# A change to a kernel

A Trainium2 kernel in raw Bass. Each change is traced through the code before it is run; then its result is given, and at the end why.

## The inputs

From the reference program:

~~~python
D_MODEL = 1024
BATCH = 1
SEQ = 512
DEPTH = 2
N_A_LAYERS = DEPTH // 2
N_B_LAYERS = DEPTH - N_A_LAYERS
D_FF = 4 * D_MODEL
NORM_EPS = 1e-6
NEG = -1e30
DIFF_HEAD_DIM = 64
DIFF_HEADS = D_MODEL // (2 * DIFF_HEAD_DIM)
Q_BLOCK = 128
REL_BUCKETS = 32
REL_MAX_DIST = 128
REL_HEADS = 2 * DIFF_HEADS
NSA_HEAD_DIM = 64
NSA_HEADS = D_MODEL // NSA_HEAD_DIM
NSA_KV_HEADS = 4
NSA_GROUP = NSA_HEADS // NSA_KV_HEADS
CMP_LEN = 32
CMP_STRIDE = 16
CMP_HIDDEN = 256
SLC_LEN = 64
SLC_TOPK = 16
SLC_FORCED_LOCAL = 2
FORCE_BONUS = 1e4
WINDOW = 512
NSA_Q_BLOCK = 32
NSA_IN_COLS = NSA_HEADS * NSA_HEAD_DIM + 3 * NSA_HEADS
KV_COLS = 6 * NSA_KV_HEADS * NSA_HEAD_DIM
DEPTH_2 = 1
D_MIX = D_MODEL
SSD_WIDTH = D_MIX // 2
SSD_HEAD_DIM = 64
SSD_HEADS = SSD_WIDTH // SSD_HEAD_DIM
SSD_GROUPS = 2
SSD_STATE = 128
SSD_CONV = 4
SSD_CHUNK = 128
ATTN_WIDTH = D_MIX // 4
ATTN_HEAD_DIM = 64
ATTN_HEADS = ATTN_WIDTH // ATTN_HEAD_DIM
ATTN_BLOCK = 128
CONV_KERNEL = 31
N_EXPERT_GROUPS = 4
def setup_inputs(seed=0):
    out = dict(first_inputs(seed))
    for name, value in second_inputs(seed + 1).items():
        if name != "x":
            out[name + "_2"] = value
    return out
def setup_inputs(seed=0):
    import zlib
    import numpy as np
    out = dict(_drawn_inputs(seed))
    spreads = {}
    factors = {'attn_norm': 4.241,
     'a_subln': 5.806,
     'kv_ada_b': 6.801,
     'kv_norm': 8.0,
     'cmp_pos': 4.323,
     'norm_mix_g_2': 5.763,
     'ssd_conv_b_2': 6.833,
     'ssd_d_2': 64.0,
     'ssd_norm_g_2': 8.0,
     'fox_f_bias_2': 48.872,
     'fox_norm_g_2': 8.0,
     'cm_conv_b_2': 8.0,
     'cm_ln_g_2': 8.0,
     'cm_ln_b_2': 8.0,
     'norm_ffn_g_2': 5.463,
     'b_router_group_2': 8.0,
     'b_router_expert_2': 8.0,
     'final_norm_g_2': 8.287}
    for name, (base, spread) in spreads.items():
        noise = np.random.default_rng([zlib.crc32(name.encode()), seed]).standard_normal(out[name].shape)
        drawn = base * np.exp(spread * noise) if base else spread * noise
        out[name] = __import__('jax').numpy.asarray(drawn.astype(out[name].dtype))
    for name, factor in factors.items():
        out[name] = (out[name] * factor).astype(out[name].dtype)
    return out
~~~

## The kernel

This version passes the check below. Parts that the changes do not touch are left out, as marked.

~~~python
import math
from contextlib import ExitStack
import numpy as np
import concourse.bass as bass
from concourse import mybir
F32 = mybir.dt.float32
I32 = mybir.dt.int32
U32 = mybir.dt.uint32
ACT = mybir.ActivationFunctionType
ALU = mybir.AluOpType
AX = mybir.AxisListType
P = 128
T = 512
NT = T // P
D = 1024
KT = D // P
CH = 4096
RING = 4
# ... lines 19 to 24 left out
BUCKETS, MAX_DIST = 32, 128
NSA_G, NSA_R = 4, 4
# ... lines 27 to 39 left out
STREAM = {}
def stream_plan():
    at = 0
# ... lines 43 to 51 left out
    at = 0
# ... lines 53 to 67 left out
    at = 0
# ... lines 69 to 76 left out
class Chain:
    def __init__(self, eng, sem, base=0):
        self.eng, self.sem, self.base, self.n = eng, sem, base, 0
    def link(self, ins):
        self.n += 1
        ins.then_inc(self.sem, 1)
        self.eng.wait_ge(self.sem, self.base + self.n)
    def round(self, it, per_round, start=0):
        self.base, self.n = start + it * per_round, 0
# ... lines 86 to 92 left out
    def sem(self, name):
        s = self.stack.enter_context(self.nc.semaphore(name))
        self.sems.append(s)
        return s
# ... lines 97 to 102 left out
    at, n = VEC[name]
    return m.vec[0:rows, at:at + n]
def con(m, name, rows=P):
    at, n = CON[name]
    return m.con[0:rows, at:at + n]
def ring_chunk(m, n):
    return m.ring[:, n % RING, :], m.full[n % RING], 16 * (n // RING + 1)
def load_stream(m, sp, n0, n1):
    first, count = STREAM["nsa"]
    for a, z, source, shift, width in ((0, first, m.stream, 0, CH), (first, first + count, m.d_nsa, first, 1024),
                                       (first + count, N_STREAM, m.stream, count, CH)):
# ... lines 114 to 132 left out
    at, n = STREAM[name]
    load_stream(m, sp, at + RING, at + n + RING)
def accumulate_ada(m, dve, ch, chunk, cvec, acc, width):
    w = chunk[:, 0:8 * width].rearrange("p (k n) -> p k n", k=8)
    ch.link(dve.tensor_scalar(acc, w[:, 0, :], cvec[:, 0:1], None, ALU.mult))
    for k in range(1, 7):
        ch.link(dve.scalar_tensor_tensor(acc, w[:, k, :], cvec[:, k:k + 1], acc, ALU.mult, ALU.add))
    return dve.scalar_tensor_tensor(acc, w[:, 7, :], cvec[:, 7:8], acc, ALU.mult, ALU.add)
def sum_rows(m, pe, acc, out, tiles):
    for j in range(tiles):
        last = pe.matmul(out[:, j:j + 1], acc[:, j * P:(j + 1) * P], m.ones[:, 0:1],
                         start=True, stop=True)
    return last
def phase_start(nc, m):
    at, n = STREAM["ada_a"]
    with Phase(nc) as ph:
        sem = ph.sem
        small, consts, xin, sig, chn, acc_ready, row_sum, mod_done, bias_mm, bias_sb, lamc, sqd, summed, rooted, inverse = (
# ... lines 151 to 154 left out
        acc = m.big[:, 0:1024].rearrange("p (b n) -> p b n", b=2)
        lamt = m.big[:, 11000:11000 + 256]
        with nc.Block(no_gpsimd_drain=True) as block:
# ... lines 158 to 185 left out
            def _(dve):
# ... lines 187 to 205 left out
                for i in range(n):
                    chunk, full, v = ring_chunk(m, at + i)
# ... lines 208 to 249 left out
def inverse_rms_rows(m, pe_done, n, dve, c1, st, sums, width, asked, rooted):
    dve.wait_ge(pe_done, n)
    if len(sums.shape) > len(st.shape):
        c1.link(dve.tensor_reduce(st, sums, AX.X, ALU.add))
        sums = st
    dve.tensor_scalar(st, sums, 1.0 / width, EPS, ALU.mult, ALU.add).then_inc(asked, 1)
    dve.wait_ge(rooted, 1)
    c1.link(dve.reciprocal(st, st))
def diagonal(m, dve, out, st):
    return dve.tensor_tensor(out.rearrange("p (i q) -> p i q", i=NT), con(m, "ident")[:, None, :].to_broadcast([P, NT, P]),
                             st[:, :, None].to_broadcast([P, NT, P]), ALU.mult)
def square_sums(m, pe, sq, out):
    for i in range(NT):
        last = pe.matmul(out[:, i:i + 1], sq[:, i * P:(i + 1) * P], m.ones[:, 0:1], start=True, stop=True)
    return last
class Squares:
    def __init__(self, m, first):
# ... lines 267 to 279 stand in the diff
        dve.wait_ge(freed, j - 1)
    dve.tensor_tensor(sq.acc, sq.acc, sq.at(j), ALU.add).then_inc(freed, 1)
def sum_squares(m, pe, out, parts):
    for i in range(NT):
        for j, (sq, factor) in enumerate(parts):
            ins = pe.matmul(out[:, i:i + 1], sq[:, i * P:(i + 1) * P], factor[:, 0:1], start=(j == 0),
                            stop=(j == len(parts) - 1))
    return ins
def spread_rows(m, pe, out, st):
    for i in range(NT):
        ins = pe.matmul(out[:, i * P:(i + 1) * P], st[:, i:i + 1].to_broadcast([P, P]), con(m, "ident"),
                        start=True, stop=True)
    return ins
def keep_busy(m, pe, bank, n):
    for _ in range(n):
        pe.matmul(m.ps[:, bank, 0:P], con(m, "ident"), con(m, "ident"), start=True, stop=True)
# ... lines 296 to 309 left out
def phase_diff(nc, m):
    at, _ = STREAM["diff"]
# ... lines 312 to 320 left out
    oT = m.oT
    sq = take(9472, 1024).rearrange("p (s t) -> p s t", s=2)
    acc = take(13568, 1024).rearrange("p (s n) -> p s n", s=2)
# ... lines 324 to 327 left out
    width = [512, 384, 384]
# ... lines 329 to 334 left out
    with Phase(nc) as ph:
        sem = ph.sem
# ... lines 337 to 342 left out
        with nc.Block(no_gpsimd_drain=True) as block:
# ... lines 344 to 357 left out
            def _(pe):
# ... lines 359 to 435 left out
                half = KT // 2
# ... lines 437 to 583 left out
def phase_residual(nc, m, name, actT, gate, gains, parts=(), silu=()):
    at, n = STREAM[name]
    sq = Squares(m, 0)
    with Phase(nc) as ph:
        sem = ph.sem
        mm, added, sqd, freed, summed, whole, rooted, inverse = (sem(x) for x in (
# ... lines 590 to 595 left out
        with nc.Block(no_gpsimd_drain=True) as block:
# ... lines 597 to 603 left out
            def _(pe):
                for c in range(2):
                    chunk, full, v = ring_chunk(m, at + c)
# ... lines 607 to 653 left out
            def _(dve):
# ... lines 655 to 657 left out
                                             ALU.mult, ALU.mult).then_inc(normed, 1)
                for j, (gain, scale) in enumerate(gains):
                    dve.scalar_tensor_tensor(m.gain[:, 8 * j:8 * j + 8], scale, 1.0, gain, ALU.add, ALU.mult)
                for j in range(8):
                    if j >= 2:
                        add_squares(dve, sq, j - 1, sqd, freed)
                    dve.wait_ge(mm, j + 1)
                    dve.scalar_tensor_tensor(m.xT[:, j, :], m.ps[:, j, :], gate[:, j:j + 1], m.xT[:, j, :],
                                             ALU.mult, ALU.add).then_inc(added, 1)
                dve.wait_ge(summed, 1)
                dve.tensor_reduce(m.st[:, 0:NT], m.ps[:, 0, 0:2 * NT].rearrange("p (j i) -> p i j", j=2), AX.X, ALU.add
                                  ).then_inc(whole, 1)
                dve.wait_ge(rooted, 1)
                dve.reciprocal(m.st[:, 0:NT], m.st[:, 0:NT]).then_inc(inverse, 1)
def phase_mlp(nc, m, name1, name2, shift, gate, cvec, mod_out, mod_bias, width, gains, inner=None):
# ... lines 673 to 696 stand in the diff
            def _(pool):
                if not fills:
                    return
                pool.memset(m.zero[:], 0.0).then_inc(zeroed, 1)
                pool.wait_ge(zeroed, 1)
                for h in range(2):
                    pool.dma_start(m.d_yt[:, h * T:(h + 1) * T].rearrange("(b p) n -> p b n", p=P),
                                   m.zero[:, None, :].to_broadcast([P, 2 * NT, T])).then_inc(m.zfill, 16)
            @block.sync
            def _(sp):
# ... lines 707 to 795 stand in the diff
                    pe.wait_ge(sqd, 8)
                    sum_squares(m, pe, m.ps[:, 1, NT:2 * NT], [(sq1.last, m.ones)]).then_inc(summed, 1)
                else:
                    pe.wait_ge(freed2, 6)
                    sum_squares(m, pe, m.ps[:, 1, 0:NT], [(sq2.acc, m.ones), (sq1.acc, m.eps)])
                    sum_squares(m, pe, m.ps[:, 2, 0:NT], [(sq1.acc, m.ones)])
                    pe.wait_ge(sqd, 8)
                    pe.wait_ge(sqd2, 8)
                    sum_squares(m, pe, m.ps[:, 1, NT:2 * NT], [(sq2.last, m.ones), (sq1.last, m.eps)]).then_inc(summed, 1)
                    sum_squares(m, pe, m.ps[:, 2, NT:2 * NT], [(sq1.last, m.ones)]).then_inc(summed, 1)
                keep_busy(m, pe, 3, 3)
                pe.wait_ge(inverse, 1)
# ... lines 808 to 818 stand in the diff
                if inner is not None:
                    act.wait_ge(whole, 2)
                    act.activation(m.st[:, NT:2 * NT], m.st[:, NT:2 * NT], ACT.Sqrt, bias=m.eps[:, 0:1], scale=1.0 / D
                                   ).then_inc(rooted, 1)
# ... lines 823 to 852 stand in the diff
                    ins = dve.scalar_tensor_tensor(g, scale, 1.0, gain, ALU.add, ALU.mult)
                    if inner is not None:
                        c1.link(ins)
                        dve.tensor_tensor(g, g, inner, ALU.mult)
                halves = lambda b: m.ps[:, b, 0:2 * NT].rearrange("p (j i) -> p i j", j=2)
                dve.wait_ge(summed, 1)
                dve.tensor_reduce(m.st[:, 0:NT], halves(1), AX.X, ALU.add).then_inc(whole, 1)
                if inner is not None:
                    dve.wait_ge(summed, 2)
                    dve.tensor_reduce(m.st[:, NT:2 * NT], halves(2), AX.X, ALU.add).then_inc(whole, 1)
                dve.wait_ge(rooted, 1)
                dve.reciprocal(m.st[:, 0:NT], m.st[:, 0:NT]).then_inc(inverse, 1)
                if inner is not None:
                    dve.wait_ge(rooted, 2)
                    dve.reciprocal(m.st[:, NT:2 * NT], m.st[:, NT:2 * NT])
def phase_cmp(nc, m):
    at, _ = STREAM["cmp"]
# ... lines 870 to 873 left out
    hid = b[:, 12288:12800].rearrange("p (s h g n) -> p s h g n", s=2, h=2, g=NSA_G)
    hkv = m.hkv
    with Phase(nc) as ph:
        sem = ph.sem
        kv, split, posd, fc, zeroed, act1, kc, vc, gl, done, hs, h_ok = (sem(s) for s in (
# ... lines 879 to 887 left out
        with nc.Block(no_gpsimd_drain=True) as block:
# ... lines 889 to 897 left out
            def _(pe):
                chunk, full, v = ring_chunk(m, at)
# ... lines 900 to 918 left out
                for s in range(2):
                    chunk, full, v = ring_chunk(m, at + 1 + s)
# ... lines 921 to 977 left out
def phase_nsa(nc, m):
    at, _ = STREAM["nsa"]
# ... lines 980 to 988 left out
    slot = lambda j: m.ring[:, (at + j) % RING, 1024:1024 + 2560].rearrange("p (h n) -> p h n", h=2)
# ... lines 990 to 1000 left out
    width = [512, 384, 384]
# ... lines 1002 to 1006 left out
    bank = lambda i, h: 2 * (i % 2) + h
# ... lines 1008 to 1010 left out
    with Phase(nc) as ph:
        sem = ph.sem
# ... lines 1013 to 1019 left out
        with nc.Block(no_gpsimd_drain=True) as block:
# ... lines 1021 to 1222 left out
            def _(dve):
# ... lines 1224 to 1243 left out
                def scale(n):
# ... lines 1245 to 1298 left out
    at = 0
# ... lines 1300 to 1307 left out
    at, n = MIX[name]
    return m.big[:, at:at + n]
def phase_mix(nc, m):
    at, _ = STREAM["mix"]
# ... lines 1312 to 1352 left out
    width = [512, 384, 384]
# ... lines 1354 to 1358 left out
    steps = [(g, c) for g in range(2) for c in range(NT)]
    early = lambda n: sum(1 for g, c in steps[:n + 1] if c < NT - 1)
    late = lambda n: sum(1 for g, c in steps[:n + 1] if c)
    with Phase(nc) as ph:
        sem = ph.sem
        (hs, h_ok, x_spread, vrows, dtf_in, vread, tile_in, ev_a, u_in, padded, conv, sig, ready, expd, summed, ac, decayed,
         chn) = (sem(s) for s in (
            "hs", "h_ok", "x_spread", "vrows", "dtf_in", "vread", "tile_in", "ev_a", "u_in", "padded", "conv", "sig", "ready",
# ... lines 1367 to 1369 left out
        nbs, nbc, score, biased, fexp, inv, scaled, tr, tr_a, tr_d, pv, o_sb = (sem(s) for s in (
            "nbs", "nbc", "score", "biased", "fexp", "inv", "scaled", "tr", "tr_a", "tr_d", "pv", "o_sb"))
        tz, zd, zo, mean_in, cent, sqd, paired, stat, rooted = (sem(s) for s in (
            "tz", "zd", "zo", "mean_in", "cent", "sqd", "paired", "stat", "rooted"))
# ... lines 1374 to 1437 left out
                def outputs(n):
                    g, c = steps[n]
                    pe.wait_ge(mready, n + 1)
                    if n == 0:
                        pe.wait_ge(ev_a, 10)
                    if n == NT:
                        pe.wait_ge(fin, 2)
                    if c:
                        pe.wait_ge(cpr, late(n))
                        pe.wait_ge(stn, early(n - 1))
                    for r2 in range(2):
                        for part in range(2 if c else 1):
                            for r in (2 * r2, 2 * r2 + 1):
                                o = 64 * (r % 2)
                                lhs = prev[:, g, r * HD:(r + 1) * HD] if part else xdt[:, n % 2, r * HD:(r + 1) * HD]
                                rhs = hn(er[:, n % 2, :])[:, r, :] if part else hn(dm[:, n % 2, :])[:, r, :]
                                last = pe.matmul(m.ps[o:o + 64, 2 + r2, c * P:(c + 1) * P], lhs, rhs,
                                                 start=(part == 0), stop=(part == 1 or c == 0))
                    last.then_inc(yd, 1)
# ... lines 1457 to 1921 left out
    at = [0]
# ... lines 1923 to 1937 left out
    first = take(NT)
# ... lines 1939 to 1955 left out
        sem = ph.sem
        tr, ev, logit, chn, eg, expd, marked, counted, base_in, prefix, slotted, ordered, hs, h_ok = (
            sem(x) for x in ("tr", "ev", "logit", "chn", "eg", "expd", "marked", "counted", "base_in", "prefix",
                             "slotted", "ordered", "hs", "h_ok"))
        picked, compared, ranked, placed, xpick, xa, zeroed = (sem(x) for x in (
            "picked", "compared", "ranked", "placed", "xpick", "xa", "zeroed"))
# ... lines 1962 to 2179 left out
    hid = two(12288, 512)
# ... lines 2181 to 2184 left out
    last = BLOCKS - 1
    yrows = [bufs[j].rearrange("p (i n) -> p i n", i=NT) for j in range(2)]
    with Phase(nc) as ph:
        sem = ph.sem
        xtr, xa, xd, g_ok, u_ok, sil, hid_ok, htr, ht_ok, dn, ya, yb = (sem(x) for x in (
            "xtr", "xa", "xd", "g_ok", "u_ok", "sil", "hid_ok", "htr", "ht_ok", "dn", "ya", "yb"))
        turned, kept, spread_ok, loose, placed, joined = (sem(x) for x in (
            "turned", "kept", "spread_ok", "loose", "placed", "joined"))
# ... lines 2193 to 2231 left out
                def product(kind, t, outs, left, k, width):
                    own = weights(kind, t)
                    for c, out in enumerate(outs):
                        for h, i in enumerate(own):
                            a, z = (0, P) if len(own) == 1 else (64 * h, 64 * h + 64)
                            ins = pe.matmul(out[a:z, :], left[:, k * P + a:k * P + z],
                                            bufs[i % WBUF][:, k * width + c * 512:k * width + (c + 1) * 512],
                                            start=(k == 0), stop=(k == (KT if width == 512 else 4) - 1))
                    return ins
# ... lines 2241 to 2318 left out
                def product(t):
                    s = t % 2
                    dve.wait_ge(u_ok, t + 1)
                    dve.wait_ge(sil, t + 1)
                    dve.tensor_tensor(hid[:, s, :], hid[:, s, :], m.ps[:, 3 + 2 * s, :], ALU.mult).then_inc(hid_ok, 1)
# ... lines 2324 to 2368 left out
    return pool.indirect_dma_start(out, None, m.d_xt, bass.IndirectOffsetOnAxis(ap=m.idx[:, place:place + 1], axis=0),
                                   bounds_check=T - 1, oob_is_err=False)
def gate_rows(m):
    at = CON["tri_ones"][0]
# ... lines 2373 to 2383 left out
        self.squared, self.rooted, self.inverse, self.ready = (sem(x) for x in ("squared", "rooted", "inverse", "ready"))
# ... lines 2385 to 2387 left out
    def squares(self, act, joined, before):
        m = self.m
        for i in range(NT):
            act.wait_ge(joined, before + NT + i + 1)
            act.activation(m.tmp[:, D:2 * D].rearrange("p (k q) -> p k q", k=KT), token_rows(m, i), ACT.Square,
                           accum_out=m.st[:, i:i + 1]).then_inc(self.squared, 1)
            act.wait_ge(self.squared, i + 1)
            act.activation(m.st[:, i:i + 1], m.st[:, i:i + 1], ACT.Sqrt, bias=m.eps[:, 0:1], scale=1.0 / D
                           ).then_inc(self.rooted, 1)
# ... lines 2397 to 2414 left out
    xt, hid, ht, spread = b[:, 14336:15360], b[:, 12288:12800], b[:, 13312:13824], m.tmp[:, 0:T]
    ident = con(m, "ident")
    with Phase(nc) as ph:
        sem = ph.sem
        xtr, xa, xd, g_ok, u_ok, sil, hid_ok, htr, ht_ok, dn, ya, yb, xin, spread_ok, loose, joined = (sem(s) for s in (
            "xtr", "xa", "xd", "g_ok", "u_ok", "sil", "hid_ok", "htr", "ht_ok", "dn", "ya", "yb", "xin", "spread_ok",
            "loose", "joined"))
# ... lines 2422 to 2523 left out
def build(nc, A, out=None, upto=99, debug=None):
# ... lines 2525 to 2535 left out
    with ExitStack() as ctx:
        sb = lambda name, shape, dt=F32: ctx.enter_context(nc.sbuf_tensor(name, shape, dt))
        m.xT = sb("xT", [P, KT, T])
        m.hT = sb("hT", [P, KT, T])
        m.ring = sb("ring", [P, RING, CH])
        m.big = sb("big", [P, 16384])
        m.tmp = sb("tmp", [P, 2048])
        m.rs = sb("rs", [P, T])
# ... lines 2544 to 2555 left out
        m.oT = sb("oT", [P, KT, T])
# ... lines 2557 to 2562 left out
        m.xin = [ctx.enter_context(nc.semaphore(f"xin{j}")) for j in range(2)]
# ... lines 2564 to 2571 left out
        m.order = sb("order", [P, EXPERTS], I32)
# ... lines 2573 to 2581 left out
        m.ps = ctx.enter_context(nc.psum_tensor("ps", [P, 8, 512], F32))
        m.full = [ctx.enter_context(nc.semaphore(f"full{i}")) for i in range(RING)]
        m.free = [ctx.enter_context(nc.semaphore(f"free{i}")) for i in range(RING)]
        steps = [
            lambda: phase_start(nc, m),
            lambda: phase_diff(nc, m),
            lambda: phase_residual(nc, m, "out_a", m.oT, m.mod0[:, 16:24], [(fl(m, "mlp_norm0"), m.mod0[:, 32:40])],
                                   [(k, m.sub[:]) for k in range(KT)]),
            lambda: phase_mlp(nc, m, "mlp1_a", "mlp2_a", m.mod0[:, 24:32], m.mod0[:, 40:48], m.cact, m.mod1,
# ... lines 2591 to 2613 left out
def chunks(w, width=512):
# ... lines 2615 to 2628 left out
    I = {k: np.asarray(v) for k, v in I.items()}
# ... lines 2630 to 2660 left out
        at, n = VEC[name]
# ... lines 2662 to 2698 left out
        at, n = CON[name]
# ... lines 2700 to 2711 left out
    half = BUCKETS // 2
# ... lines 2713 to 2747 left out
~~~

## The check

Each version is built for the chip and then run in the instruction-level simulator with its race detector on. The run must end, and the outputs must be finite and agree with the reference within bounds. A version can fail by a data race, a semaphore race, a deadlock, NaN or inf, wrong values, a read of memory that it has not written, or a refusal by the build. The simulator fills memory that was never written with NaN and refuses most reads of bytes that still belong to an earlier tile.

## Change 1, to the kernel above

~~~diff
--- before.py
+++ after.py
@@ -267,13 +267,14 @@
         self.acc = m.hT[:, first + 2, :]
         self.last = m.hT[:, first + 1, :]
         self.at = lambda j: self.acc if j == 0 else m.hT[:, first + j % 2, :]
-def square_rows(m, act, sq, scale, j, freed, sqd):
+def square_rows(m, act, sq, scale, j, freed, sqd, tile=None):
+    f = j if tile is None else tile
     if j >= 3:
         act.wait_ge(freed, j - 2)
     if scale is None:
-        act.activation(sq.at(j), m.xT[:, j, :], ACT.Square).then_inc(sqd, 1)
+        act.activation(sq.at(j), m.xT[:, f, :], ACT.Square).then_inc(sqd, 1)
     else:
-        act.activation(sq.at(j), m.xT[:, j, :], ACT.Square, scale=scale[:, j:j + 1]).then_inc(sqd, 1)
+        act.activation(sq.at(j), m.xT[:, f, :], ACT.Square, scale=scale[:, f:f + 1]).then_inc(sqd, 1)
 def add_squares(dve, sq, j, sqd, freed):
     dve.wait_ge(sqd, j + 1)
     if j >= 2:
@@ -673,24 +674,52 @@
     hid = m.big[:, :].rearrange("p (f t) -> p f t", f=32)
     tiles = width // P
     acc = m.tmp[:, 0:1024].rearrange("p (s n) -> p s n", s=2)
-    rl = m.tmp[:, 1024:2048].rearrange("p (s n) -> p s n", s=2)
-    def modulations(dve, c1, j, n, it, acc_ready, row_sum, mod_done):
-        slot = n % RING
-        dve.wait_ge(m.full[slot], 16 * (n // RING + 1 + it))
-        accumulate_ada(m, dve, c1, m.ring[:, slot, :], cvec, acc[:, j_par(n), 0:width], width).then_inc(acc_ready, 1)
-        dve.wait_ge(acc_ready, j + 1)
-        dve.sem_inc(m.free[slot], 1)
-        dve.wait_ge(row_sum, j + 1)
-        dve.tensor_tensor(mod_out[:, bass.ds(tiles * j, tiles)], m.ps[:, 7, 0:tiles],
-                          mod_bias[:, bass.ds(tiles * j, tiles)], ALU.add).then_inc(mod_done, 1)
+    oflat = m.oT[:].rearrange("p k t -> p (k t)")
+    H = T // 2
+    PRODUCTS = 7
     at, n = STREAM[name1]
     fills = name1 == "mlp1_b"
     def j_par(n):
         return (n // 2) % 2
+    def ada_steps(dve, c1, slot, par, k0, k1, acc_ready):
+        w = m.ring[:, slot, 0:8 * width].rearrange("p (k n) -> p k n", k=8)
+        a = acc[:, par, 0:width]
+        for k in range(k0, k1):
+            if k == 0:
+                ins = dve.tensor_scalar(a, w[:, 0, :], cvec[:, 0:1], None, ALU.mult)
+            else:
+                ins = dve.scalar_tensor_tensor(a, w[:, k, :], cvec[:, k:k + 1], a, ALU.mult, ALU.add)
+            if k < 7:
+                c1.link(ins)
+            else:
+                ins.then_inc(acc_ready, 1)
+    def ada_release(dve, slot, j, acc_ready):
+        dve.wait_ge(acc_ready, j + 1)
+        dve.sem_inc(m.free[slot], 1)
+    def ada_bias(dve, o, j, row_sum, mod_done):
+        dve.wait_ge(row_sum, j + 1)
+        dve.tensor_tensor(mod_out[:, o:o + tiles], m.ps[:, 7, 0:tiles], mod_bias[:, o:o + tiles], ALU.add).then_inc(mod_done, 1)
+    quad = lambda buf, o: buf[:, o:o + 4 * H].rearrange("p (k t) -> p k t", k=4)
+    t1, t2, t4 = (quad(oflat, 4 * H * j) for j in range(3))
+    s1, s2 = (oflat[:, 3072 + 512 * j:3584 + 512 * j].rearrange("p (k f) -> p k f", k=4) for j in range(2))
+    s4 = m.rs[:].rearrange("p (k f) -> p k f", k=4)
+    p1, u2, u3, u4 = (m.tmp[:, 1024 + H * j:1024 + H * (j + 1)] for j in range(4))
+    bank = dict(P1=0, P6=1, P5=2, P7=3, P2=4, P4=5, P3=6)
+    b11, b12, b21, b22 = m.hT[:, 0:4, 0:H], m.hT[:, 0:4, H:T], m.hT[:, 4:8, 0:H], m.hT[:, 4:8, H:T]
+    pairs = [(c, q) for c in range(1, 8) for q in range(2)]
+    def chunk1(c):
+        return (at + 2 * c) % RING, 16 * ((at + 2 * c) // RING + 1)
+    def quarters(c, q):
+        w = m.ring[:, chunk1(c)[0], :].rearrange("p (k n) -> p k n", k=8)
+        lo, hi = slice(q * P, (q + 1) * P), slice(256 + q * P, 256 + (q + 1) * P)
+        return w[:, 0:4, lo], w[:, 4:8, lo], w[:, 0:4, hi], w[:, 4:8, hi]
     with Phase(nc) as ph:
         sem = ph.sem
-        mm, relu, sq, acc_ready, row_sum, mod_done, chn, zeroed, hs, h_ok = (sem(s) for s in (
-            "mm", "relu", "sq", "acc_ready", "row_sum", "mod_done", "chn", "zeroed", "hs", "h_ok"))
+        mm, relu, acc_ready, row_sum, mod_done, chn, zeroed, hs, h_ok = (sem(s) for s in (
+            "mm", "relu", "acc_ready", "row_sum", "mod_done", "chn", "zeroed", "hs", "h_ok"))
+        prod, t_ok, t3_ok, s12_ok, s3_ok, s4_ok, p1_ok, u2_ok, u3_ok, u4_ok, c11, c12, c21, c22, flat = (sem(s) for s in (
+            "prod", "t_ok", "t3_ok", "s12_ok", "s3_ok", "s4_ok", "p1_ok", "u2_ok", "u3_ok", "u4_ok", "c11", "c12", "c21",
+            "c22", "flat"))
         outs = [(shift, m.hT)]
         with nc.Block(no_gpsimd_drain=True) as block:
             @block.gpsimd
@@ -707,89 +736,238 @@
                 prefetch(m, sp, name1)
             @block.tensor
             def _(pe):
-                pe.sem_inc(relu, 4)
-                pe.sem_inc(mod_done, 1)
+                def modulation_rows(j):
+                    pe.wait_ge(acc_ready, j + 1)
+                    if j:
+                        pe.wait_ge(mod_done, j)
+                    sum_rows(m, pe, acc[:, j_par(at + 2 * j + 1), :], m.ps[:, 7, 0:tiles], tiles).then_inc(row_sum, 1)
+                def product(name, a, b):
+                    out = m.ps[:, bank[name], 0:H]
+                    for k in range(4):
+                        ins = pe.matmul(out, a[:, k, :], b[:, k, :], start=(k == 0), stop=(k == 3))
+                    ins.then_inc(prod, 1)
                 keep_busy(m, pe, 5, 7)
-                with pe.Fori(0, 4) as it:
-                    for c in range(2):
-                        nn = at + 2 * c
-                        pe.wait_ge(m.full[nn % RING], 16 * (nn // RING + 1 + it))
-                        w = m.ring[:, nn % RING, :].rearrange("p (k n) -> p k n", k=8)
-                        for j in range(4):
-                            pe.wait_ge(relu, 8 * it + 4 * c + j + 1)
-                            for k in range(KT):
-                                if c == 0 and j == 0:
-                                    pe.wait_ge(h_ok, k + 1)
-                                last = pe.matmul(m.ps[:, j, :], w[:, k, j * P:(j + 1) * P], m.hT[:, k, :],
-                                                 start=(k == 0), stop=(k == KT - 1))
-                            last.then_inc(mm, 1)
-                        pe.wait_ge(mm, 8 * it + 4 * c + 4)
-                        pe.sem_inc(m.free[nn % RING], 1)
-                        pe.wait_ge(acc_ready, 2 * it + c + 1)
-                        pe.wait_ge(mod_done, 2 * it + c + 1)
-                        sum_rows(m, pe, acc[:, j_par(nn + 1), :], m.ps[:, 7, 0:tiles], tiles).then_inc(row_sum, 1)
+                chunk, full, v = ring_chunk(m, at)
+                pe.wait_ge(full, v)
+                w = chunk.rearrange("p (k n) -> p k n", k=8)
+                for j in range(4):
+                    for k in range(KT):
+                        if j == 0:
+                            pe.wait_ge(h_ok, k + 1)
+                        last = pe.matmul(m.ps[:, j, :], w[:, k, j * P:(j + 1) * P], m.hT[:, k, :],
+                                         start=(k == 0), stop=(k == KT - 1))
+                    last.then_inc(mm, 1)
+                pe.wait_ge(mm, 4)
+                pe.sem_inc(m.free[at % RING], 1)
+                pe.wait_ge(t_ok, 1)
+                pe.wait_ge(relu, 4)
+                for i, (c, q) in enumerate(pairs):
+                    if q == 0:
+                        pe.wait_ge(m.full[chunk1(c)[0]], chunk1(c)[1])
+                    a11, a12, a21, a22 = quarters(c, q)
+                    if i:
+                        pe.wait_ge(p1_ok, i)
+                    product("P1", a11, b11)
+                    pe.wait_ge(s12_ok, i + 1)
+                    if i:
+                        pe.wait_ge(u2_ok, i)
+                    product("P6", s2, t2)
+                    if i:
+                        pe.wait_ge(u4_ok, i)
+                        pe.wait_ge(c22, i)
+                    product("P5", s1, t1)
+                    if q == 0:
+                        modulation_rows(c - 1)
+                    if i:
+                        pe.wait_ge(u3_ok, i)
+                    pe.wait_ge(s3_ok, i + 1)
+                    pe.wait_ge(t3_ok, 1)
+                    product("P7", a21, b12)
+                    if i:
+                        pe.wait_ge(c11, i)
+                    product("P2", a12, b21)
+                    if i:
+                        pe.wait_ge(c21, i)
+                    product("P4", a22, t4)
+                    if i:
+                        pe.wait_ge(c12, i)
+                    pe.wait_ge(s4_ok, i + 1)
+                    product("P3", s4, b22)
+                    if q == 1:
+                        pe.wait_ge(prod, PRODUCTS * (i + 1))
+                        pe.sem_inc(m.free[chunk1(c)[0]], 1)
+                modulation_rows(7)
             @block.scalar
             def _(act):
-                act.sem_inc(sq, 2)
+                def squared(f, h, n):
+                    part = hid[:, f, h * H:(h + 1) * H]
+                    act.activation(part, part, ACT.Relu).then_inc(flat, 1)
+                    act.wait_ge(flat, n)
+                    act.activation(part, part, ACT.Square)
                 shift_rows(act, outs, hs, h_ok)
-                with act.Fori(0, 4) as it:
-                    for c in range(8):
-                        act.wait_ge(mm, 8 * it + c + 1)
-                        act.wait_ge(sq, 8 * it + c + 1)
-                        act.activation(rl[:, c % 2, :], m.ps[:, c % 4, :], ACT.Relu).then_inc(relu, 1)
-                        act.wait_ge(relu, 8 * it + c + 5)
-                        act.activation(hid[:, bass.ds(8 * it + c, 1), :].rearrange("p o t -> p (o t)"),
-                                       rl[:, c % 2, :], ACT.Square).then_inc(sq, 1)
+                for j in range(4):
+                    act.wait_ge(mm, j + 1)
+                    act.activation(hid[:, j, :], m.ps[:, j, :], ACT.Relu).then_inc(relu, 1)
+                    act.wait_ge(relu, j + 1)
+                    act.activation(hid[:, j, :], hid[:, j, :], ACT.Square)
+                for i, (c, q) in enumerate(pairs):
+                    f, g = 4 * c + q, 4 * c + 2 + q
+                    act.wait_ge(prod, PRODUCTS * i + 1)
+                    if i:
+                        act.wait_ge(c11, i)
+                    act.activation(p1, m.ps[:, bank["P1"], 0:H], ACT.Copy).then_inc(p1_ok, 1)
+                    act.wait_ge(c22, i + 1)
+                    squared(g, 1, 4 * i + 1)
+                    act.wait_ge(c11, i + 1)
+                    squared(f, 0, 4 * i + 2)
+                    act.wait_ge(c21, i + 1)
+                    squared(g, 0, 4 * i + 3)
+                    act.wait_ge(c12, i + 1)
+                    squared(f, 1, 4 * i + 4)
             @block.vector
             def _(dve):
                 c1 = Chain(dve, chn)
+                def sums_a(c, q):
+                    a11, a12, a21, a22 = quarters(c, q)
+                    if q == 0:
+                        dve.wait_ge(m.full[chunk1(c)[0]], chunk1(c)[1])
+                    c1.link(dve.tensor_tensor(s1, a21, a22, ALU.add))
+                    dve.tensor_tensor(s2, s1, a11, ALU.subtract).then_inc(s12_ok, 1)
+                    dve.tensor_tensor(a21, a11, a21, ALU.subtract).then_inc(s3_ok, 1)
+                def sums_b(c, q, i):
+                    dve.wait_ge(s12_ok, i + 1)
+                    dve.tensor_tensor(s4, quarters(c, q)[1], s2, ALU.subtract).then_inc(s4_ok, 1)
+                def ada(c, k0, k1):
+                    n1 = at + 2 * c + 1
+                    if k0 == 0:
+                        dve.wait_ge(m.full[n1 % RING], 16 * (n1 // RING + 1))
+                    ada_steps(dve, c1, n1 % RING, j_par(n1), k0, k1, acc_ready)
+                    if k1 == 8:
+                        ada_release(dve, n1 % RING, c, acc_ready)
                 scale_rows(m, dve, outs, hs)
-                with dve.Fori(0, 4) as it:
-                    c1.round(it, 14)
-                    for c in range(2):
-                        modulations(dve, c1, 2 * it + c, at + 2 * c + 1, it, acc_ready, row_sum, mod_done)
+                dve.wait_ge(h_ok, KT)
+                c1.link(dve.tensor_tensor(t1, b12, b11, ALU.subtract))
+                c1.link(dve.tensor_tensor(t2, b22, t1, ALU.subtract))
+                dve.tensor_tensor(t4, b21, t2, ALU.subtract).then_inc(t_ok, 1)
+                ada(0, 0, 8)
+                sums_a(*pairs[0])
+                sums_b(*pairs[0], 0)
+                dve.wait_ge(mm, 4)
+                dve.wait_ge(t_ok, 1)
+                dve.tensor_tensor(b12, b22, b12, ALU.subtract).then_inc(t3_ok, 1)
+                for i, (c, q) in enumerate(pairs):
+                    f, g = 4 * c + q, 4 * c + 2 + q
+                    ps = lambda name: m.ps[:, bank[name], 0:H]
+                    done = PRODUCTS * i
+                    dve.wait_ge(p1_ok, i + 1)
+                    dve.wait_ge(prod, done + 2)
+                    dve.tensor_tensor(u2, p1, ps("P6"), ALU.add).then_inc(u2_ok, 1)
+                    ada(c, 4 * q, 4 * q + 1)
+                    dve.wait_ge(u2_ok, i + 1)
+                    dve.wait_ge(prod, done + 3)
+                    dve.tensor_tensor(u4, u2, ps("P5"), ALU.add).then_inc(u4_ok, 1)
+                    if q == 0:
+                        ada_bias(dve, tiles * (c - 1), c - 1, row_sum, mod_done)
+                    dve.wait_ge(prod, done + 4)
+                    dve.tensor_tensor(u3, u2, ps("P7"), ALU.add).then_inc(u3_ok, 1)
+                    dve.wait_ge(u3_ok, i + 1)
+                    dve.tensor_tensor(hid[:, g, H:T], u3, ps("P5"), ALU.add).then_inc(c22, 1)
+                    if i + 1 < len(pairs):
+                        sums_a(*pairs[i + 1])
+                    dve.wait_ge(prod, done + 5)
+                    dve.tensor_tensor(hid[:, f, 0:H], p1, ps("P2"), ALU.add).then_inc(c11, 1)
+                    ada(c, 4 * q + 1, 4 * q + 3)
+                    dve.wait_ge(prod, done + 6)
+                    dve.tensor_tensor(hid[:, g, 0:H], u3, ps("P4"), ALU.add).then_inc(c21, 1)
+                    dve.wait_ge(prod, done + 7)
+                    dve.wait_ge(u4_ok, i + 1)
+                    dve.tensor_tensor(hid[:, f, H:T], u4, ps("P3"), ALU.add).then_inc(c12, 1)
+                    if i + 1 < len(pairs):
+                        sums_b(*pairs[i + 1], i + 1)
+                    ada(c, 4 * q + 3, 4 * q + 4)
+                ada_bias(dve, tiles * 7, 7, row_sum, mod_done)
     at2, n2 = STREAM[name2]
     sq1, sq2 = Squares(m, 0), Squares(m, 3)
-    bank = lambda half, j: j if half == 0 else (4, 5, 6, 0)[j]
+    steps = [(half, c, k) for half in range(2) for c in range(4) for k in range(4)]
+    order = [4 * half + j for half in range(2) for j in (2, 3, 0, 1)]
+    flat_h = m.hT[:].rearrange("p k t -> p (k t)")
+    v1, v2, v3, v4 = oflat[:, 3072:3584], oflat[:, 3584:4096], flat_h[:, 3072:3584], flat_h[:, 3584:4096]
+    cres = m.rs[:]
+    def chunk2(half, c):
+        return (at2 + 2 * (4 * half + c)) % RING, 16 * ((at2 + 2 * (4 * half + c)) // RING + 1)
+    def weight_quarters(half, c, k):
+        w = m.ring[:, chunk2(half, c)[0], :].rearrange("p (k n) -> p k n", k=8)
+        return w[:, k, 0:256], w[:, 4 + k, 0:256], w[:, k, 256:512], w[:, 4 + k, 256:512]
+    def row_quarters(c, k):
+        return hid[:, 8 * c + k, 0:H], hid[:, 8 * c + k, H:T], hid[:, 8 * c + 4 + k, 0:H], hid[:, 8 * c + 4 + k, H:T]
+    def sums_of(s):
+        return [oflat[:, 1536 * (s % 2) + 256 * j:1536 * (s % 2) + 256 * (j + 1)] for j in range(6)]
     with Phase(nc) as ph:
         sem = ph.sem
-        mm, used, added, acc_ready, row_sum, mod_done, chn, sqd, freed, sqd2, freed2, summed, whole, rooted, inverse = (
-            sem(s) for s in ("mm", "used", "added", "acc_ready", "row_sum", "mod_done", "chn", "sqd", "freed", "sqd2",
+        added, acc_ready, row_sum, mod_done, chn, sqd, freed, sqd2, freed2, summed, whole, rooted, inverse = (
+            sem(s) for s in ("added", "acc_ready", "row_sum", "mod_done", "chn", "sqd", "freed", "sqd2",
                              "freed2", "summed", "whole", "rooted", "inverse"))
+        prod, st12_ok, st3_ok, st4_ok, p1_ok, u2_ok, u4_ok, u3_ok, c22_ok, c11_ok, c21_ok, c12_ok, scaled = (
+            sem(s) for s in ("prod", "st12_ok", "st3_ok", "st4_ok", "p1_ok", "u2_ok", "u4_ok", "u3_ok", "c22_ok", "c11_ok",
+                             "c21_ok", "c12_ok", "scaled"))
         with nc.Block(no_gpsimd_drain=True) as block:
             @block.sync
             def _(sp):
                 prefetch(m, sp, name2)
             @block.tensor
             def _(pe):
-                for half in range(2):
-                    for c in range(4):
-                        i = 4 * half + c
-                        nn = at2 + 2 * i
-                        chunk, full, v = ring_chunk(m, nn)
-                        pe.wait_ge(full, v)
-                        w = chunk.rearrange("p (k n) -> p k n", k=8)
-                        for j in range(4):
-                            if half and c == 0 and j == 3:
-                                pe.wait_ge(added, 1)
-                            for k in range(8):
-                                last = pe.matmul(m.ps[:, bank(half, j), :], w[:, k, j * P:(j + 1) * P], hid[:, 8 * c + k, :],
-                                                 start=(c == 0 and k == 0), stop=(c == 3 and k == 7))
-                            if c == 3:
-                                last.then_inc(mm, 1)
-                            elif j == 3:
-                                last.then_inc(used, 1)
-                            if j == 1:
-                                pe.wait_ge(acc_ready, i + 1)
-                                if i >= 1:
-                                    pe.wait_ge(mod_done, i)
-                                sum_rows(m, pe, acc[:, j_par(nn + 1), :], m.ps[:, 7, 0:tiles], tiles).then_inc(row_sum, 1)
-                        if c == 3:
-                            pe.wait_ge(mm, 4 * half + 4)
-                        else:
-                            pe.wait_ge(used, 3 * half + c + 1)
-                        pe.sem_inc(m.free[nn % RING], 1)
-                pe.wait_ge(added, 4)
+                def modulation_rows(j):
+                    pe.wait_ge(acc_ready, j + 1)
+                    if j:
+                        pe.wait_ge(mod_done, j)
+                    sum_rows(m, pe, acc[:, j_par(at2 + 2 * j + 1), :], m.ps[:, 7, 0:tiles], tiles).then_inc(row_sum, 1)
+                for s, (half, c, k) in enumerate(steps):
+                    first, final = c == 0 and k == 0, c == 3 and k == 3
+                    def product(name, a, b):
+                        for q in range(2):
+                            ins = pe.matmul(m.ps[:, bank[name], q * H:(q + 1) * H], a[:, q * P:(q + 1) * P], b,
+                                            start=(first and q == 0), stop=(final and q == 1))
+                        ins.then_inc(prod, 1)
+                    slot, v = chunk2(half, c)
+                    if k == 0:
+                        pe.wait_ge(m.full[slot], v)
+                    a11, a12, a21, a22 = weight_quarters(half, c, k)
+                    b11, b12, b21, b22 = row_quarters(c, k)
+                    s1, s2, s4, t1, t2, t4 = sums_of(s)
+                    if first and half:
+                        pe.wait_ge(p1_ok, 1)
+                    product("P1", a11, b11)
+                    if s == 0:
+                        product("P2", a12, b21)
+                    if first and half:
+                        pe.wait_ge(u2_ok, 1)
+                    pe.wait_ge(st12_ok, s + 1)
+                    product("P6", s2, t2)
+                    if first and half:
+                        pe.wait_ge(u4_ok, 1)
+                        pe.wait_ge(c22_ok, 1)
+                    product("P5", s1, t1)
+                    if first and half:
+                        pe.wait_ge(u3_ok, 1)
+                    pe.wait_ge(st3_ok, s + 1)
+                    product("P7", a21, b12)
+                    if first and half:
+                        pe.wait_ge(c11_ok, 1)
+                    if s:
+                        product("P2", a12, b21)
+                    if first and half:
+                        pe.wait_ge(c21_ok, 1)
+                    pe.wait_ge(st4_ok, s + 1)
+                    product("P4", a22, t4)
+                    if first and half:
+                        pe.wait_ge(c12_ok, 1)
+                    product("P3", s4, b22)
+                    if k == 2:
+                        modulation_rows(4 * half + c)
+                    if k == 3:
+                        pe.wait_ge(prod, PRODUCTS * (s + 1))
+                        pe.sem_inc(m.free[slot], 1)
+                pe.wait_ge(added, 6)
                 pe.wait_ge(freed, 6)
                 if inner is None:
                     sum_squares(m, pe, m.ps[:, 1, 0:NT], [(sq1.acc, m.ones)])
@@ -808,11 +986,16 @@
                 spread_rows(m, pe, m.ps[:, 7, :], m.st[:, 0:NT])
             @block.scalar
             def _(act):
-                for j in range(8):
-                    act.wait_ge(added, j + 1)
-                    if inner is not None:
-                        square_rows(m, act, sq2, inner, j, freed2, sqd2)
-                    square_rows(m, act, sq1, None, j, freed, sqd)
+                for half in range(2):
+                    act.wait_ge(prod, PRODUCTS * (16 * half + 15) + 1)
+                    if half:
+                        act.wait_ge(c21_ok, 1)
+                    act.activation(v1, m.ps[:, bank["P1"], :], ACT.Copy).then_inc(p1_ok, 1)
+                    for j in range(4 * half, 4 * half + 4):
+                        act.wait_ge(added, j + 1)
+                        if inner is not None:
+                            square_rows(m, act, sq2, inner, j, freed2, sqd2, order[j])
+                        square_rows(m, act, sq1, None, j, freed, sqd, order[j])
                 act.wait_ge(whole, 1)
                 bias = m.eps[:, 0:1] if inner is None else m.eps2[:]
                 act.activation(m.st[:, 0:NT], m.st[:, 0:NT], ACT.Sqrt, bias=bias, scale=1.0 / D).then_inc(rooted, 1)
@@ -823,30 +1006,95 @@
             @block.vector
             def _(dve):
                 c1 = Chain(dve, chn)
-                for half in range(2):
-                    for c in range(4):
-                        i = 4 * half + c
-                        slot = (at2 + 2 * i + 1) % RING
-                        dve.wait_ge(m.full[slot], 16 * ((at2 + 2 * i + 1) // RING + 1))
-                        par = j_par(at2 + 2 * i + 1)
-                        accumulate_ada(m, dve, c1, m.ring[:, slot, :], cvec, acc[:, par, 0:width], width
-                                       ).then_inc(acc_ready, 1)
-                        dve.wait_ge(acc_ready, i + 1)
-                        dve.sem_inc(m.free[slot], 1)
-                        dve.wait_ge(row_sum, i + 1)
-                        o = tiles * (8 + i)
-                        dve.tensor_tensor(mod_out[:, o:o + tiles], m.ps[:, 7, 0:tiles],
-                                          mod_bias[:, o:o + tiles], ALU.add).then_inc(mod_done, 1)
-                        if c == 3:
-                            for j in range(4):
-                                f = 4 * half + j
-                                if f >= 2:
-                                    add_squares(dve, sq1, f - 1, sqd, freed)
-                                    if inner is not None:
-                                        add_squares(dve, sq2, f - 1, sqd2, freed2)
-                                dve.wait_ge(mm, f + 1)
-                                dve.scalar_tensor_tensor(m.xT[:, f, :], m.ps[:, bank(half, j), :], gate[:, f:f + 1],
-                                                         m.xT[:, f, :], ALU.mult, ALU.add).then_inc(added, 1)
+                def sums(s):
+                    half, c, k = steps[s]
+                    a11, a12, a21, a22 = weight_quarters(half, c, k)
+                    b11, b12, b21, b22 = row_quarters(c, k)
+                    s1, s2, s4, t1, t2, t4 = sums_of(s)
+                    if k == 0:
+                        dve.wait_ge(m.full[chunk2(half, c)[0]], chunk2(half, c)[1])
+                    if s >= 2:
+                        dve.wait_ge(prod, PRODUCTS * (s - 1))
+                    c1.link(dve.tensor_tensor(s1, a21, a22, ALU.add))
+                    dve.tensor_tensor(s2, s1, a11, ALU.subtract).then_inc(chn, 1)
+                    c1.n += 1
+                    if half == 0:
+                        c1.link(dve.tensor_tensor(t1, b12, b11, ALU.subtract))
+                        dve.tensor_tensor(t2, b22, t1, ALU.subtract).then_inc(st12_ok, 1)
+                        dve.tensor_tensor(a21, a11, a21, ALU.subtract).then_inc(chn, 1)
+                        c1.n += 1
+                        dve.tensor_tensor(b12, b22, b12, ALU.subtract).then_inc(st3_ok, 1)
+                    else:
+                        c1.link(dve.tensor_tensor(t2, b11, b12, ALU.add))
+                        dve.tensor_tensor(t1, b22, t2, ALU.subtract).then_inc(st12_ok, 1)
+                        dve.tensor_tensor(a21, a11, a21, ALU.subtract).then_inc(st3_ok, 1)
+                    dve.wait_ge(st12_ok, s + 1)
+                    c1.link(dve.tensor_tensor(s4, a12, s2, ALU.subtract))
+                    dve.tensor_tensor(t4, b21, t2, ALU.subtract).then_inc(st4_ok, 1)
+                def joined(f, h):
+                    for q in range(2):
+                        x = m.xT[:, f + q, h * H:(h + 1) * H]
+                        ins = dve.scalar_tensor_tensor(x, cres[:, q * H:(q + 1) * H], gate[:, f + q:f + q + 1], x, ALU.mult, ALU.add)
+                        c1.n += 1
+                        ins.then_inc(chn, 1)
+                        if f % 4 == 2 and h == 0 or f % 4 == 0 and h == 1:
+                            dve.wait_ge(chn, c1.n)
+                            dve.sem_inc(added, 1)
+                    dve.wait_ge(chn, c1.n)
+                def outputs(half):
+                    ps = lambda name: m.ps[:, bank[name], :]
+                    done = PRODUCTS * (16 * half + 15)
+                    f = 4 * half
+                    dve.wait_ge(p1_ok, half + 1)
+                    dve.wait_ge(prod, done + 2)
+                    dve.tensor_tensor(v2, v1, ps("P6"), ALU.add).then_inc(u2_ok, 1)
+                    dve.wait_ge(u2_ok, half + 1)
+                    dve.wait_ge(prod, done + 3)
+                    dve.tensor_tensor(v4, v2, ps("P5"), ALU.add).then_inc(u4_ok, 1)
+                    dve.wait_ge(prod, done + 4)
+                    dve.tensor_tensor(v3, v2, ps("P7"), ALU.add).then_inc(u3_ok, 1)
+                    dve.wait_ge(u3_ok, half + 1)
+                    dve.tensor_tensor(cres, v3, ps("P5"), ALU.add).then_inc(c22_ok, 1)
+                    dve.wait_ge(c22_ok, half + 1)
+                    joined(f + 2, 1)
+                    dve.wait_ge(prod, done + 5)
+                    dve.tensor_tensor(cres, v1, ps("P2"), ALU.add).then_inc(c11_ok, 1)
+                    dve.wait_ge(c11_ok, half + 1)
+                    joined(f, 0)
+                    dve.wait_ge(prod, done + 6)
+                    dve.tensor_tensor(cres, v3, ps("P4"), ALU.add).then_inc(c21_ok, 1)
+                    dve.wait_ge(c21_ok, half + 1)
+                    joined(f + 2, 0)
+                    dve.wait_ge(prod, done + 7)
+                    dve.wait_ge(u4_ok, half + 1)
+                    dve.tensor_tensor(cres, v4, ps("P3"), ALU.add).then_inc(c12_ok, 1)
+                    dve.wait_ge(c12_ok, half + 1)
+                    joined(f, 1)
+                def squares(j):
+                    if 1 <= j <= 6:
+                        add_squares(dve, sq1, j, sqd, freed)
+                        if inner is not None:
+                            add_squares(dve, sq2, j, sqd2, freed2)
+                sums(0)
+                for s, (half, c, k) in enumerate(steps):
+                    if s + 1 < len(steps):
+                        sums(s + 1)
+                    i = 4 * half + c
+                    n2 = at2 + 2 * i + 1
+                    if k == 0:
+                        dve.wait_ge(m.full[n2 % RING], 16 * (n2 // RING + 1))
+                    if k < 3:
+                        ada_steps(dve, c1, n2 % RING, j_par(n2), (0, 3, 6)[k], (3, 6, 8)[k], acc_ready)
+                    if k == 2:
+                        ada_release(dve, n2 % RING, i, acc_ready)
+                    if k == 3:
+                        ada_bias(dve, tiles * (8 + i), i, row_sum, mod_done)
+                    if half and c == 0 and k < 3:
+                        squares(k + 1)
+                    if c == 3 and k == 3:
+                        outputs(half)
+                for j in range(4, 7):
+                    squares(j)
                 dve.wait_ge(mod_done, 8)
                 for j, (gain, scale) in enumerate(gains):
                     g = m.gain[:, 8 * j:8 * j + 8]
~~~

### Trace

**Step 1. Hunks in order.**
- `square_rows` gains `tile`, so the source row of `xT` can differ from ring index `j`.
- Phase 1 setup: the `Fori` loops go. New buffers are `oflat` (oT), `m.rs`, `tmp[1024:2048]`. Banks are P1=0, P6=1, P5=2, P7=3, P2=4, P4=5, P3=6. There are 15 new semaphores.
- Phase 1 PE: chunk 0 directly, then 14 pairs of 7 products.
- Phase 1 ACT: relu and square in place. Phase 1 DVE: sums, outputs, ada steps.
- Phase 2 setup and PE: 32 steps of 7 accumulated products. ACT copies P1 and squares in the order 2,3,0,1.
- Phase 2 DVE: `sums`, `joined`, `outputs`, `squares`.

**Step 2. Is the algebra right?** s1=a21+a22, s2=s1-a11, s3=a11-a21, s4=a12-s2; t1=b12-b11, t2=b22-t1, t3=b22-b12, t4=b21-t2. Then u2=P1+P6, u3=u2+P7, u4=u2+P5; C11=P1+P2, C12=u4+P3, C21=u3+P4, C22=u3+P5. The sign of t4 is flipped and C21 adds, which agrees. `quarters` gives K-low/out-low, K-high/out-low, K-low/out-high, K-high/out-high, which is A11, A12, A21, A22 of the transposed weight. Output tiles 4c+q and 4c+2+q match columns `q*P` and `256+q*P`. In phase 2's second half b12 already holds b22-b12, so `t2 = b11 + b12` equals the old b22-t1, and `t1 = b22 - t2` restores b12-b11. Values hold.

**Step 3. Buffer extents.** oT has 8*512=4096 columns: t1, t2, t4 take 0..3072, s1 and s2 3072..4096. p1..u4 take tmp 1024..2048, beside acc at 0..1024. s4 fills rs (512). In phase 2, sums use oflat 0..3072 by parity, v1 and v2 3072..4096, v3 and v4 are hT rows 6 and 7; the squares use rows 0..2 and 3..5. No overlap. Whether oT or rs is live across the MLP depends on left-out lines.

**Step 4. Phase 1 PSUM reuse.** At i=0, `pe.wait_ge(relu, 4)` covers ACT's reads of banks 0..3. At i=1, P1 waits `p1_ok` 1, P6 `u2_ok` 1, P5 both `u4_ok` and `c22` 1, P7 `u3_ok`, P2 `c11`, P4 `c21`, P3 `c12`. Each bank's readers are exactly those. Bank 7 is guarded by `mod_done`.

**Step 5. Phase 1 SBUF reuse.** `sums_a(i+1)` rewrites s1 and s2 after prod 7i+4, past P6 and P5. s4 is rewritten after prod 7i+7. ACT rewrites p1 after `c11` i, when DVE has read it. b12 is overwritten after `mm` 4 and `t_ok` 1, so chunk 0 has finished with hT. P7 waits `t3_ok`. hid quarters are written by DVE and squared after their own c-semaphore; `flat` runs 4i+1..4i+4, i=13 ending at 56.

**Step 6. Phase 1 ring and modulation.** Chunk c waits 16*((at+2c)//4+1), the old 16*(n//4+1+it) with c=2it+c'. Frees: chunk 0 once, each other chunk at q=1, each ada chunk once. `sums_a` for chunk c+1 needs the slot freed by chunk c-1, already done. ada(c) runs 0-1, 1-3, 3-4, 4-5, 5-7, 7-8 over two pairs, so `acc_ready` reaches c+1 before `modulation_rows(c)` in the next chunk. `ada_bias(c-1)` waits `row_sum` c, issued after P5, while DVE has only asked for P5. The last is j=7 after the loop. acc parity c is rewritten only after bias c-2. No cycle.

**Step 7. Phase 2 accumulation.** `start=(first and q == 0)` clears the 2 KiB bank's bits; q=1 then finds bits clear and overwrites, and later steps add. This is the disjoint-column idiom of the Trainium skill's PSUM page: first_mm only on the first matmul in the bank. q=0 never gets stop, which that page says has no effect. Output is 256 fp32 columns, legal.

**Step 8. Phase 2 sums.** For s=2 DVE waits prod 7, for s=16 prod 105: all readers of that parity buffer (step s-2) are done. `chn`: half 0 counts s1, s2, t1, a21, s4. `c1.link` for t1 waits for s2 as well, so `st12_ok` covers s1, s2, t1, t2. Does P7 see the new a21? It waits only `st3_ok`, incremented by the b12 subtraction issued after a21's write on the same DVE queue. a21 itself increments `chn`, waited on only at s4. The Trainium skill calls VectorE's queue strict FIFO and says the next op normally starts after the pipe empties, yet warns that this is no same-engine read fence. Here the reader is another engine behind a later DVE completion. The skill does not state in-order DVE completion outright, so this remains the thinnest ordering; half 1 puts `st3_ok` on a21 itself.

**Step 9. Phase 2 outputs at s=15.** done=105. Product order there is P1,P6,P5,P7,P2,P4,P3, matching done+1..+7; the s=0 exception (P2 early) is never read by count. ACT's v1 copy waits 106, then for half 1 waits 218 and `c21_ok` 1, later than v1's reader `c11_ok`. PE step 16 waits on all reader semaphores. sums(16) was issued before outputs(0), so PE is not blocked on it. `cres` is rewritten only after `joined` ends on `chn`.

**Step 10. added and squares.** `added` rises in `joined(f+2,0)` for f+2, f+3 and in `joined(f,1)` for f, f+1, each after both halves: order 2,3,0,1 matches `order`. ACT j=3 needs `freed` 1, given by `squares(1)` at s=16; `squares(3)` at s=18 needs `sqd` 4, which then arrives. j=4 and 5 need freed 2 and 3; j=6 and 7 need 4 and 5, from the final loop. freed ends at 6, the PE wait. The same counts hold for sq2. `last` is row first+1, and j=7 writes it.

**Step 11. Tail banks.** `added` 6 implies the P6, P5 and P7 reads are over before `sum_squares` writes banks 1 and 2 and `keep_busy` bank 3. `spread_rows` waits `inverse`. `mod_done` reaches 8 before the gains.

**Step 12. Phase 2 modulation.** `ada_steps` covers 0-3, 3-6, 6-8 at k=0,1,2. PE sums rows after P3 of k=2; DVE's bias at k=3 first needs prod 7s, which is that P3. It closes.

**Step 13. Legality.** Every added tensor_tensor has at most one PSUM input; all start at partition 0. Fp32 reassociation adds only a few rounding steps.

**Step 14. Weighing.** No failing line appears. The riskiest new access is P7's read of the rewritten a21 in half 0, closed by `pe.wait_ge(st3_ok, s + 1)` only through DVE queue order. A data race there is the chief alternative; unseen users of oT and rs come next. The forecast is a pass.

Verdict before the run: it passes the check (chance of passing: 70 in 100).

### Result

The version passed the check. It also gave the right result on a Trainium2 chip.

## Why change 1 passed

A near version failed with a data race:

~~~text
RaceCondition: Single-core race (core 0)
WRITE(rs) without proper synchronization with prior op READ(rs) which is DVE instruction #796, but this WRITE is only synchronized with DVE instructions through #795.
Prior Instruction I-4855 : DVE TensorScalarPtr wait:S[c22_ok]>=1 out=[dt.float32@xT_set+1280:[[4096, 128], [1, 256]]] in=[dt.float32@rs_set:[[512, 128], [1, 256]], dt.float32@mod0_set+42:[[48, 128], [1, 1]], dt.float32@xT_set+1280:[[4096, 128], [1, 256]]] op0=AluOpType.mult reverse0=False op1=AluOpType.add reverse1=False apply_transpose=False is_tensor_scalar_addr=False is_scalar_tensor_tensor=True is_tensor_tensor_scan=False negate_second_output=False  update:S[chn]++1
[cut]
~~~

From that version to this one:

~~~diff
--- before.py
+++ after.py
@@ -1041,4 +1041,5 @@
                             dve.wait_ge(chn, c1.n)
                             dve.sem_inc(added, 1)
+                    dve.wait_ge(chn, c1.n)
                 def outputs(half):
                     ps = lambda name: m.ps[:, bank[name], :]
~~~

The easiest break is the reuse of `cres = m.rs[:]`. `outputs` writes it four times per half, and between writes `joined` reads it with two `scalar_tensor_tensor` instructions, each incrementing `chn`. The final `dve.wait_ge(chn, c1.n)` in `joined` makes DVE wait for both reads before the next write.

The near version lacks only that line. Its message names a read with `wait:S[c22_ok]>=1`, output `xT_set+1280` (2*512+256) and gate `mod0_set+42` (40+2). That is `joined(f + 2, 1)` with f=0, q=0. For f+2=2 and h=1 the condition `f % 4 == 2 and h == 0 or f % 4 == 0 and h == 1` is false, so nothing waited. The racing write is likely `dve.tensor_tensor(cres, v1, ps("P2"), ALU.add)`; the printed message does not name it. `joined(f, 0)` is exposed the same way. The other two calls wait inside the branch.

The rule comes from the message: a DVE write after a DVE read of the same bytes counts as synchronized only through completions that a wait or an explicit drain covers, here "only synchronized with DVE instructions through #795". The semaphore page adds that same-engine waits are often required. The near version on a chip: not run.

The trace in hindsight. The forecast was right. Step 9 decided it: "`cres` is rewritten only after `joined` ends on `chn`" names the line whose absence raced, though step 14 ranked a different access as the riskiest.

Step 12 is false in one trip: "DVE's bias at k=3 first needs prod 7s". At s=31, `if s + 1 < len(steps)` skips `sums`, so no prod wait precedes it; `ada_bias` waits on `row_sum` 8, which suffices.

Step 8's doubt about the rewritten `a21` in half 0 is settled for the checker: `st3_ok` from the later DVE instruction was accepted. The correct chip output does not prove completion order. Step 3 left the liveness of `oT` and `rs` to left-out lines; the passing run raises no conflict.

To carry over. When one scratch buffer is refilled several times on the same Vector queue, check that on every path a wait that covers the last read, or an explicit drain, comes before the next write, and evaluate conditional waits for each call's arguments.
